# A change to a kernel

A Trainium2 kernel in Tile for eight cores. Each change is traced through the code before it is run; then its result is given, and at the end why.

## The inputs

From the reference program:

~~~python
D_MODEL = 1024
BATCH = 1
SEQ = 512
DEPTH = 2
N_MIXERS = 2
GDN_HEADS = 8
GDN_DK = 128
GDN_DV = 128
GDN_CONV = 4
GDN_CHUNK = 64
GDN_IN = 2 * GDN_HEADS * GDN_DK + 2 * GDN_HEADS * GDN_DV + 2 * GDN_HEADS
DSA_HEADS = 16
DSA_QK_DIM = 64
DSA_V_DIM = 64
DSA_Q_LORA = 256
DSA_KV_LORA = 256
IDX_HEADS = 8
IDX_DIM = 64
TOPK_MAX = 256
Q_BLOCK = 128
DSA_IN = DSA_Q_LORA + DSA_KV_LORA + IDX_DIM + IDX_HEADS
FFN_HIDDEN = -(-8 * D_MODEL // (3 * 256)) * 256
NORM_EPS = 1e-6
L2_EPS = 1e-6
kernel_name = "hybrid_gdn_dsa_sandwich_adaln_trunk"
~~~

The reference program's inputs, by name, type and shape, before any split over the cores:

~~~text
x: bfloat16 [1, 512, 1024]
c: bfloat16 [1, 1024]
ada_w: bfloat16 [2, 1024, 6144]
ada_b: bfloat16 [2, 6144]
norm_g: bfloat16 [2, 4, 1024]
ffn_w_in: bfloat16 [2, 1024, 5632]
ffn_w_out: bfloat16 [2, 2816, 1024]
gdn_w_in: bfloat16 [1, 1024, 4112]
gdn_conv_w: bfloat16 [1, 4, 3072]
gdn_a_log: bfloat16 [1, 8]
gdn_dt_bias: bfloat16 [1, 8]
gdn_norm_g: bfloat16 [1, 128]
gdn_w_out: bfloat16 [1, 1024, 1024]
dsa_w_in: bfloat16 [1, 1024, 584]
dsa_q_norm_g: bfloat16 [1, 256]
dsa_kv_norm_g: bfloat16 [1, 256]
dsa_w_uq: bfloat16 [1, 256, 1024]
dsa_w_uk: bfloat16 [1, 16, 64, 256]
dsa_w_uv: bfloat16 [1, 16, 256, 64]
dsa_w_qidx: bfloat16 [1, 256, 512]
dsa_kidx_ln_g: bfloat16 [1, 64]
dsa_kidx_ln_b: bfloat16 [1, 64]
dsa_w_out: bfloat16 [1, 1024, 1024]
~~~

## The kernel

This version passes the check below. Parts that the changes do not touch are left out, as marked.

~~~python
import numpy as np
import ml_dtypes
import concourse.bass as bass
from concourse import mybir
F32 = mybir.dt.float32
F16 = mybir.dt.float16
BF16 = mybir.dt.bfloat16
AF = mybir.ActivationFunctionType
ALU = mybir.AluOpType
AX = mybir.AxisListType
ALL = ("core_a", "core_b", "hbm")
GROUPS = [list(range(8))]
DEBUG = False
DBG = []
SZ = {}
NEG = -float(2.0 ** 100)
def input_shard_spec():
    return {
        "ffn_w_out": (None, ALL, None),
    }
def _tables():
    i = np.arange(128)
# ... lines 23 to 38 left out
        np.concatenate([ii, zz], axis=0), np.concatenate([zz, ii], axis=0),
# ... lines 40 to 50 left out
def kernel(tc, ins, outs):
    nc = tc.nc
    out = outs[0]
    PE, V, S, P, SY = nc.tensor, nc.vector, nc.scalar, nc.gpsimd, nc.sync
# ... lines 55 to 61 left out
    with contextlib.ExitStack() as st:
# ... lines 63 to 65 left out
        SHARE = {
# ... lines 67 to 79 left out
        def sb(shape, dt, name, pool=cp):
            if DEBUG:
                SZ[SHARE.get(name, name)] = int(np.prod(shape[1:])) * (4 if dt == F32 else 2)
            return pool.tile(shape, dt, name=name, tag=SHARE.get(name, name))
        def psum(shape, dt, name="ps"):
            return ps.tile(shape, dt, name=name, tag="bank", bufs=4)
        def psh(shape, dt, name="psh"):
            return ps.tile(shape, dt, name=name, tag="half", bufs=4)
        def dbg(name, ap, shape):
            if DEBUG:
                d = nc.dram_tensor("dbg_" + name, shape, F32)
                DBG.append("dbg_" + name)
                P.dma_start(out=d[:], in_=ap)
        def bc(ap, n):
            return ap.unsqueeze(2).to_broadcast([ap.shape[0], ap.shape[1], n])
        def bcm(ap, n):
            return ap.unsqueeze(1).to_broadcast([ap.shape[0], n, ap.shape[1]])
        NOSYNC = mybir.DependencyInfo(mybir.DependencyClass.NoSync, mybir.DependencyReason.DATA)
        chain = {}
        def load(eng, out, in_):
            i = eng.dma_start(out=out, in_=in_)
            k = id(eng)
            if k in chain:
                tc.add_manual_dep(i.ins, chain[k].ins.name, NOSYNC, reason="queue order")
            chain[k] = i
            return i
# ... lines 106 to 128 left out
        wg = sb([128, 8, 514], BF16, "wg")
# ... lines 130 to 136 left out
        P.dma_start(out=rows[76:78, :], in_=ins["dsa_q_norm_g"][0].rearrange("(k p) -> k p", p=128))
        P.dma_start(out=rows[78:80, :], in_=ins["dsa_kv_norm_g"][0].rearrange("(k p) -> k p", p=128))
        P.dma_start(out=rows[80:81, :], in_=ins["gdn_norm_g"][:, :])
# ... lines 140 to 149 left out
        wdi = sb([128, 8, 584], BF16, "wdi")
# ... lines 151 to 155 left out
        def load_wfi(l):
            src = ins["ffn_w_in"][l].rearrange("(k p) n -> p k n", p=128)
            for h in range(2):
                load(SY, wfi[l][:, :, h * 352:(h + 1) * 352], src[:, :, bass.ds(pid * 352 + h * 2816, 352)])
        def load_wfo(l):
            load(SY, wfo[l][:, 0:2, :], ins["ffn_w_out"][l, 0:256, :].rearrange("(k p) n -> p k n", p=128))
            load(SY, wfo[l][0:96, 2, :], ins["ffn_w_out"][l, 256:352, :])
        def loads_gated(after):
            V.tensor_copy(wg[0:1, 0, 0:512].rearrange("p (s c) -> p s c", c=128)[:, :, 0], after.to_broadcast([1, 4]))
            for s4 in (3, 1, 0, 2):
                load(SY, wg[:, :, s4 * 128:(s4 + 1) * 128], gw[:, :, bass.ds(pid * 128 + s4 * 1024, 128)])
            load(SY, c16[:], t16[:, 128:c16_np.shape[1]])
            load(SY, cb[:], tb[:])
            load(SY, cf[:], tf[:])
            load(SY, ada[0][:, :, 256:768], aw[0][:, :, bass.ds(pid * 512 + 2048, 512)])
            load(SY, ada[1][:], aw[1][:, :, bass.ds(pid * 768, 768)])
            load(SY, xo[:], ins["x"][0, bass.ds(pid * 64, 64), :])
            load_wfi(0)
        scr = sb([1, 4], F32, "scr")
        scr16 = sb([1, 4], F16, "scr16")
        def loads_gated2(after):
            load(SY, scr[:, 0:1], after)
            load(SY, wgo[:], ins["gdn_w_out"][0].rearrange("(h p) n -> p h n", p=128))
            load_wfo(0)
            load(SY, wdi[:], ins["dsa_w_in"][0].rearrange("(k p) n -> p k n", p=128))
        def loads_gated3(after):
            load(SY, scr16[:, 1:2], after)
            load(SY, cmask[:], tcm[bass.ds(pid * 128, 128), :])
            load(SY, wqi[:], ins["dsa_w_qidx"][0].rearrange("(k p) n -> p k n", p=128))
            load(SY, wdo[:], ins["dsa_w_out"][0].rearrange("(h p) n -> p h n", p=128))
            load_wfi(1)
            load(SY, wuq[:], ins["dsa_w_uq"][0].rearrange("(k p) n -> p k n", p=128))
        def loads_gated4(after):
            load(SY, scr16[:, 0:1], after)
            load_wfo(1)
            load(SY, wuk[:], ins["dsa_w_uk"][0].rearrange("(j e) d c -> (e d) j c", e=2))
            for ct in range(2):
                load(SY, wuv[:, ct, :, :], ins["dsa_w_uv"][0, :, ct * 128:(ct + 1) * 128, :].rearrange("h c v -> c h v"))
        id16 = id16t[:]
        def lmask(n):
            return c16[:, 128 * n:128 + 128 * n]
# ... lines 197 to 199 left out
        oneb = cba[:, 128:256]
# ... lines 201 to 209 left out
        def act_set(name):
            ld = S.preload_act_table_set(name)
            for u in cur["users"] + ([cur["load"]] if cur["load"] is not None else []):
                tc.add_manual_dep(ld.ins, u.ins.name, NOSYNC, reason="table order")
            cur["load"], cur["users"] = ld, []
        def act(*a, **kw):
            i = S.activation(*a, **kw)
            tc.add_manual_dep(i.ins, cur["load"].ins.name, NOSYNC, reason="table order")
            cur["users"].append(i)
            return i
        LNEXP, SILU = "natural_log_exp_and_others", "silu_and_others"
        act_set(LNEXP)
        def rsqrt(dst, src, scale, tmp):
            act(tmp, src, AF.Ln, bias=eps[0:src.shape[0], :], scale=scale)
            act(dst, tmp, AF.Exp, scale=-0.5)
# ... lines 225 to 228 left out
        ce = sb([128, 8], F32, "ce")
        act(ce[:], cT[:], AF.Exp, scale=-1.0)
        V.tensor_scalar(ce[:], ce[:], 1.0, None, ALU.add)
        V.reciprocal(ce[:], ce[:])
        cact = sb([128, 8], F16, "cact")
        lastc = V.tensor_tensor(cact[:], ce[:], cT[:], ALU.mult)
        def order(later, earlier):
            tc.add_manual_dep(later.ins, earlier.ins.name, NOSYNC, reason="issue order")
        def warm(rhs, n, after=None):
            wp_ = psh([128, 512], F32)
            for _ in range(n):
                i = PE.matmul(wp_[:], idb if rhs.dtype == BF16 else id16, rhs, start=True, stop=True)
                if after is not None:
                    order(i, after)
                after = i
            return after
        ssx = sb([128, 4], F32, "ssx")
        junk = sb([128, 1024], BF16, "junk")
# ... lines 247 to 250 left out
        for t in range(4):
            if t % 2 == 0:
                S.activation(junk[:], xr[:, t, :], AF.Square, accum_out=ssx[:, t:t + 1])
        sqv = V.tensor_tensor_reduce(junkv[:], xr[:, 1, :], xr[:, 1, :], 1.0, 0.0, ALU.mult, ALU.add, ssx[:, 1:2])
        order(sqv, lastc)
        def scales(i):
            t = 2 * i
            rsqrt(rx[:, t:t + 2], ssx[:, t:t + 2], 1.0 / 1024, tmp4[:, t:t + 2])
            for tt in (t, t + 1):
                V.tensor_scalar(dr[:, tt, :], id16, rx[:, tt:tt + 1], None, ALU.mult)
        scales(0)
        warm(xr[:, 0, 0:512], 3)
        mark = {}
        def ada_stage(name, cols):
            n = len(cols)
            mp = psh([128, n], F32)
            for j, (l, c) in enumerate(cols):
                for k in range(8):
                    last = PE.matmul(mp[:, j:j + 1], ada[l][:, k, c:c + 128], cact[:, k:k + 1], start=k == 0, stop=k == 7)
            if name == "a":
                warm(xr[:, 1, 0:512], 3, last)
            ml = sb([128, n], F32, f"ml{name}")
            cp_ = V.tensor_copy(ml[:], mp[:])
            mark[name] = cp_
            if name == "a":
                loads_gated(ml[0:1, 0:1])
                sqv3 = V.tensor_tensor_reduce(junkv[:], xr[:, 3, :], xr[:, 3, :], 1.0, 0.0, ALU.mult, ALU.add, ssx[:, 3:4])
                order(sqv3, cp_)
                scales(1)
            ma = sb([128, 8, n], F32, f"ma{name}")
            with tc.collective(replica_groups=GROUPS, shared_outs=[ma[:]], sems=1) as cc:
                (recv,) = cc.sems
                inc = cc.remote_dma_broadcast_einops(ma[:], ml[:], remote_sem=recv, repeat="R p f -> S p R f")
                cc.wait_inc(recv, inc, acquire=[ma[:]])
            return ma
        m0 = sb([128, 48], F32, "m0")
        m1 = sb([128, 48], F32, "m1")
        m0a = ada_stage("a", ((0, 0), (0, 128)))
        bps = psum([128, 96], BF16)
        PE.transpose(bps[:], brow[:], idb[0:96, 0:96])
        abT = sb([128, 96], F32, "abT")
        order(V.tensor_copy(abT[:], bps[:]), mark["a"])
        vps = psum([128, 128], BF16)
        PE.transpose(vps[:], rows[:], idb)
        vec = sb([128, 128], F32, "vec")
        V.tensor_copy(vec[:], vps[:])
        V.tensor_tensor(m0[:, 0:16], m0a[:].rearrange("p r j -> p (r j)"), abT[:, 0:16], ALU.add)
        A1 = sb([128, 8], F32, "A1")
        mark["A1"] = V.scalar_tensor_tensor(A1[:], m0[:, 8:16], 1.0, vec[:, 0:8], ALU.add, ALU.mult)
        SH1 = m0[:, 0:8]
        def mod_vectors(l, m, which):
            b0 = which * 24
            g_in = vec[:, l * 32 + which * 16:l * 32 + which * 16 + 8]
            g_out = vec[:, l * 32 + which * 16 + 8:l * 32 + which * 16 + 16]
            a = sb([128, 8], F32, f"A{l}{which}")
            V.scalar_tensor_tensor(a[:], m[:, b0 + 8:b0 + 16], 1.0, g_in, ALU.add, ALU.mult)
            g = sb([128, 8], F32, f"G{l}{which}")
            V.scalar_tensor_tensor(g[:], m[:, b0 + 16:b0 + 24], 1.0, g_out, ALU.add, ALU.mult)
            sh = sb([128, 8], F16, f"SH{l}{which}")
            V.tensor_copy(sh[:], m[:, b0:b0 + 8])
            return a, sh, g
        hT2 = [sb([128, 4, 512], F16, f"hT{i}") for i in range(2)]
        hT = [hT2[k // 4][:, k % 4, :] for k in range(8)]
        tps_ = [(psum if k % 2 else psh)([128, 512], F32) for k in range(8)]
        for i in range(2):
            for k in range(8):
                for t in (2 * i, 2 * i + 1):
                    PE.matmul(tps_[k][:, t * 128:(t + 1) * 128], xr[:, t, k * 128:(k + 1) * 128], dr[:, t, :], start=True, stop=True)
        for k in range(8):
            if k % 2 == 0:
                V.tensor_scalar(hT[k], tps_[k][:], A1[:, k:k + 1], SH1[:, k:k + 1], ALU.mult, ALU.add)
            else:
                S.activation(hT[k], tps_[k][:], AF.Identity, bias=SH1[:, k:k + 1], scale=A1[:, k:k + 1])
        def ffn_bias(l, SH):
            bp = psum([128, 6], F32)
            for i in range(6):
                off = (i % 2) * 352 + (i // 2) * 128
                m = 128 if i < 4 else 96
                for k in range(8):
                    PE.matmul(bp[0:m, i:i + 1], wfi[l][:, k, off:off + m], SH[:, k:k + 1], start=k == 0, stop=k == 7)
            bh = sb([128, 6], F32, f"bh{l}")
            S.activation(bh[:, 0:4], bp[:, 0:4], AF.Copy)
            S.activation(bh[0:96, 4:6], bp[0:96, 4:6], AF.Copy)
            return bh
        bap = psh([128, 4, 2], F32)
        for n in range(4):
            for k in range(8):
                PE.matmul(bap[:, n, :], hT[k][:, n * 128:(n + 1) * 128], wg[:, k, 512:514], start=k == 0, stop=k == 7)
        ba = sb([128, 4, 2], F32, "ba")
        V.tensor_copy(ba[:], bap[:])
        bT, aT = ba[:, :, 0], ba[:, :, 1]
        diag = sb([128, 12, 128], BF16, "diag")
        for i in (4, 5, 6, 7, 0, 1, 2, 3, 8, 9, 10, 11):
            P.tensor_scalar(diag[:, i, :], idb, vec[:, 64 + i:65 + i], 0.0, ALU.mult, ALU.add)
        up = sb([128, 3, 515], F16, "up")
        V.memset(up[:, :, 0:3], 0.0)
        sT = sb([128, 3, 512], F16, "sT")
        zp = psum([128, 512], F32)
        for k in range(8):
            PE.matmul(zp[:], wg[:, k, 384:512], hT[k], start=k == 0, stop=k == 7)
        zraw = sb([128, 512], F16, "zraw")
        V.tensor_copy(zraw[:], zp[:])
        cvs = {}
        def proj(sg, before=None):
            pp = psum([128, 512], F32)
            for k in range(8):
                PE.matmul(pp[:], wg[:, k, sg * 128:(sg + 1) * 128], hT[k], start=k == 0, stop=k == 7)
            i = V.tensor_copy(up[:, sg, 3:515], pp[:])
            if before is not None:
                order(i, before)
        def conv(sg):
            cv = psum([128, 512], F32)
            for j in range(4):
                PE.matmul(cv[:], diag[:, sg * 4 + j, :], up[:, sg, j:j + 512], start=j == 0, stop=j == 3)
            cvs[sg] = cv
        proj(1)
        lnb = sb([128, 4], F32, "lnb")
        act(lnb[:], bT, AF.Exp, scale=-1.0)
        beta = sb([128, 4], F32, "beta")
        V.tensor_scalar(beta[:], lnb[:], 1.0, None, ALU.add)
        V.reciprocal(beta[:], beta[:])
        hsf = sb([128, 2], F32, "hsf")
        order(V.tensor_copy(hsf[:], hsc[:]), mark["A1"])
        ealog = sb([128, 1], F32, "ealog")
        act(ealog[:], hsf[:, 0:1], AF.Exp)
        ya = sb([128, 4], F32, "ya")
        V.tensor_scalar(ya[:], aT, hsf[:, 1:2], None, ALU.add)
        yn = sb([128, 4], F32, "yn")
        V.scalar_tensor_tensor(yn[:], ya[:], -1.0, ya[:], ALU.mult, ALU.min)
        act(yn[:], yn[:], AF.Exp)
        act(yn[:], yn[:], AF.Ln, bias=1.0)
        V.scalar_tensor_tensor(yn[:], ya[:], 0.0, yn[:], ALU.max, ALU.add)
        gg = sb([128, 4], F32, "gg")
        V.tensor_scalar(gg[:], yn[:], ealog[:], -1.0, ALU.mult, ALU.mult)
        act_set(SILU)
        zs = sb([128, 512], F16, "zs")
        act(zs[:], zraw[:], AF.Silu)
        g16 = sb([128, 8], F16, "g16")
        V.tensor_copy(g16[:, 0:4], gg[:])
        V.tensor_tensor(g16[:, 4:8], gg[:], g16[:, 0:4], ALU.subtract)
        g32 = sb([128, 8], F32, "g32")
        V.tensor_copy(g32[:], g16[:])
        proj(0)
        conv(1)
        act(sT[:, 1, :], cvs[1][:], AF.Silu)
        conv(0)
        act(sT[:, 0, :], cvs[0][:], AF.Silu)
        act_set(LNEXP)
        bg = [sb([128, 4, 128], F16, f"bg{i}") for i in range(2)]
        for i in range(2):
            for n in range(4):
                V.tensor_scalar(bg[i][:, n, :], mB, g32[:, 4 * i + n:4 * i + n + 1], None, ALU.mult)
        dps = psh([128, 4, 128], F32)
        dtp = psh([128, 4, 128], F32)
        for n in range(4):
            for i in range(2):
                PE.matmul(dps[:, n, :], bg[i][:, n, :], mA, start=i == 0, stop=i == 1)
        PE.matmul(dtp[:], idb, bcm(negt, 4), start=True, stop=False, skip_group_check=True)
        for i in range(2):
            PE.matmul(dtp[:], mA, bg[i][:], start=False, stop=i == 1, skip_group_check=True)
        lnq = sb([128, 1], F32, "lnq")
        V.memset(lnq[:], -0.5 * float(np.log(128.0)))
        qkh = {}
        decT = sb([128, 4, 128], F16, "decT")
        dec = sb([128, 4, 128], F16, "dec")
        nbs = {}
        for sg in (1, 0):
            sqT = sb([128, 512], BF16, f"sqT{sg}")
            V.tensor_tensor(sqT[:], sT[:, sg, :], sT[:, sg, :], ALU.mult)
            nbs[sg] = psh([128, 512], F32)
            PE.matmul(nbs[sg][:], oneb, sqT[:], start=True, stop=True)
        def unit(sg, before=None):
            rt = sb([128, 512], F32, f"nrt{sg}")
            i = act(rt[:], nbs[sg][:], AF.Ln, bias=eps[:])
            if before is not None:
                order(i, before)
            rr = sb([128, 512], F16, f"nr{sg}")
            if sg == 1:
                i = act(rr[:], rt[:], AF.Exp, scale=-0.5)
            else:
                i = act(rr[:], rt[:], AF.Exp, scale=-0.5, bias=lnq[:])
            h = sb([128, 4, 128], F16, "khT" if sg == 1 else "qhT")
            j = V.tensor_tensor(h[:].rearrange("p a b -> p (a b)"), sT[:, sg, :], rr[:], ALU.mult)
            qkh[sg] = h
            return i, j
        ik, jk = unit(1)
        khT = qkh[1]
        kkp = psh([128, 4, 128], F32)
        for n in range(4):
            PE.matmul(kkp[:, n, :], khT[:, n, :], khT[:, n, :], start=True, stop=True)
        idec = act(dec[:], dps[:], AF.Exp)
        order(idec, ik)
        V.tensor_tensor(dec[:], dec[:], bc(beta[:], 128), ALU.mult)
        iq, jq = unit(0, idec)
        L = sb([128, 4, 128], F16, "L")
        LM = sb([128, 7, 4, 128], F16, "LM")
        X = sb([128, 4, 128], F16, "X0")
        Y = sb([128, 4, 128], F16, "Y0")
        for hf in range(2):
            sl = slice(2 * hf, 2 * hf + 2)
            V.tensor_tensor(L[:, sl], kkp[:, sl], dec[:, sl], ALU.mult)
            V.tensor_tensor(LM[:, 0, sl], L[:, sl], bcm(lmask(0), 2), ALU.mult)
            ix = V.tensor_tensor(X[:, sl], LM[:, 0, sl], bcm(id16, 2), ALU.add)
            yp = psh([128, 2, 128], F16)
            for n in (2 * hf, 2 * hf + 1):
                PE.transpose(yp[:, n - 2 * hf, :], X[:, n, :], id16)
            S.activation(Y[:, sl], yp[:], AF.Copy)
        for i in range(1, 7):
            lm_ = (V if i in (1, 2) else P).tensor_tensor(LM[:, i], L[:], bcm(lmask(i), 4), ALU.mult)
            if i == 1:
                ilm = lm_
        order(jq, ilm)
        act(decT[:], dtp[:], AF.Exp)
        proj(2, ilm)
        conv(2)
        grp = psum([128, 4, 128], F32)
        for i in range(2):
            PE.matmul(grp[:], oneb, bg[i][:], start=i == 0, stop=i == 1)
        egb = sb([128, 4, 128], F16, "egb")
        act(egb[:], grp[:], AF.Exp)
        gps = psh([128, 8], F32)
        for i in range(2):
            PE.matmul(gps[:, 0:4], mB, g16[:, 4 * i:4 * i + 4], start=i == 0, stop=i == 1)
        for i in range(2):
            PE.matmul(gps[:, 4:8], oneb, g16[:, 4 * i:4 * i + 4], start=i == 0, stop=i == 1)
        gc = sb([128, 8], F32, "gc")
        V.tensor_copy(gc[:], gps[:])
        eg = sb([128, 8], F32, "eg")
        act(eg[:], gc[:], AF.Exp)
        egr = sb([128, 4], F32, "egr")
        V.tensor_tensor(egr[:], gc[:, 4:8], gc[:, 0:4], ALU.subtract)
        act(egr[:], egr[:], AF.Exp)
        begs = sb([128, 4], F32, "begs")
        V.tensor_tensor(begs[:], beta[:], eg[:, 0:4], ALU.mult)
        vraw = sb([128, 512], F16, "vraw")
        V.tensor_copy(vraw[:], cvs[2][:])
        ve = sb([128, 512], F32, "ve")
        act(ve[:], vraw[:], AF.Exp, scale=-1.0)
        act(ve[:], ve[:], AF.Ln, bias=1.0)
        act(ve[:], ve[:], AF.Exp, scale=-1.0)
        P.tensor_tensor(sT[:, 2, :], vraw[:], ve[:], ALU.mult)
        qhT = qkh[0]
        mb = ada_stage("b", [(0, 256 + 128 * j) for j in range(4)] + [(1, 128 * j) for j in range(6)])
        loads_gated2(mb[0:1, 0, 0:1])
        def level(lev, X, Y):
            Xn = sb([128, 4, 128], F16, f"X{lev}")
            Yn = sb([128, 4, 128], F16, f"Y{lev}")
            Pn = sb([128, 4, 128], F16, f"P{lev}")
            last = lev == 6
            for n in range(4):
                p1 = psh([128, 128], F32)
                PE.matmul(p1[:], LM[:, lev, n, :], Y[:, n, :], start=True, stop=True)
                V.tensor_copy(Pn[:, n, :], p1[:])
                y1 = psum([128, 128], F32)
                PE.matmul(y1[:], id16, Y[:, n, :], start=True, stop=False)
                PE.matmul(y1[:], X[:, n, :], Pn[:, n, :], start=False, stop=True)
                S.activation(Yn[:, n, :], y1[:], AF.Copy)
                if not last:
                    x1 = psum([128, 128], F32)
                    PE.matmul(x1[:], id16, X[:, n, :], start=True, stop=False)
                    PE.matmul(x1[:], Pn[:, n, :], X[:, n, :], start=False, stop=True)
                    if n % 2 == 0:
                        V.tensor_copy(Xn[:, n, :], x1[:])
                    else:
                        S.activation(Xn[:, n, :], x1[:], AF.Copy)
            return Xn, Yn
        X, Y = level(1, X, Y)
        X, Y = level(2, X, Y)
        V.tensor_tensor(m0[:, 16:48].rearrange("p (r j) -> p r j", j=4), mb[:, :, 0:4], abT[:, 16:48].rearrange("p (r j) -> p r j", j=4), ALU.add)
        _, _, GA1 = mod_vectors(0, m0, 0)
        A2, SH2, GA2 = mod_vectors(0, m0, 1)
        kge = sb([128, 4, 128], F16, "kge")
        kd = sb([128, 4, 128], F16, "kd")
        vb = sb([128, 4, 128], F16, "vb")
        rkp = psh([128, 4, 128], F16)
        rvp = psh([128, 4, 128], F16)
        for n in range(4):
            PE.transpose(rkp[:, n, :], khT[:, n, :], id16)
            PE.transpose(rvp[:, n, :], sT[:, 2, n * 128:(n + 1) * 128], id16)
        X, Y = level(3, X, Y)
        kro = sb([128, 4, 128], F16, "kro")
        S.activation(kro[:], rkp[:], AF.Copy)
        vro = sb([128, 4, 128], F16, "vro")
        S.activation(vro[:], rvp[:], AF.Copy)
        P.tensor_tensor(kge[:], kro[:], bc(begs[:], 128), ALU.mult)
        P.tensor_tensor(vb[:], vro[:], bc(beta[:], 128), ALU.mult)
        P.tensor_tensor(kd[:], kro[:], bc(egr[:], 128), ALU.mult)
        X, Y = level(4, X, Y)
        qkp = psh([128, 4, 128], F32)
        for n in range(4):
            PE.matmul(qkp[:, n, :], khT[:, n, :], qhT[:, n, :], start=True, stop=True)
        atT = sb([128, 4, 128], F16, "atT")
        V.tensor_tensor(atT[:], qkp[:], decT[:], ALU.mult)
        qgT = sb([128, 4, 128], F16, "qgT")
        P.tensor_tensor(qgT[:], qhT[:], egb[:], ALU.mult)
        X, Y = level(5, X, Y)
        X, Y = level(6, X, Y)
        wtp = psh([128, 4, 128], F32)
        for n in range(1, 4):
            PE.matmul(wtp[:, n, :], kge[:, n, :], Y[:, n, :], start=True, stop=True)
        wT = sb([128, 4, 128], F16, "wT")
        S.activation(wT[:, 1:4, :], wtp[:, 1:4, :], AF.Copy, scale=-1.0)
        vn = sb([128, 4, 128], F16, "vn")
        S16 = [sb([128, 128], F16, f"S16_{n}") for n in range(4)]
        oT = sb([128, 8, 64], F16, "oT")
        oTf = oT[:].rearrange("p a b -> p (a b)")
        ops = {}
        def scan_out(n):
            cs = slice(n * 128, (n + 1) * 128)
            on = psum([128, 128], F32)
            PE.matmul(on[:], oneb, ops[n][:], start=True, stop=True)
            rot = sb([128, 128], F32, f"rot{n}")
            ro = sb([128, 128], F16, f"ro{n}")
            rsqrt(ro[:], on[:], 1.0 / 128, rot[:])
            (V if n == 3 else P).tensor_tensor(oTf[:, cs], oTf[:, cs], ro[:], ALU.mult)
        for n in range(4):
            cs = slice(n * 128, (n + 1) * 128)
            vp = psh([128, 128], F32)
            PE.matmul(vp[:], Y[:, n, :], vb[:, n, :], start=True, stop=n == 0)
            if n > 0:
                PE.matmul(vp[:], wT[:, n, :], S16[n - 1][:], start=False, stop=True)
            V.tensor_copy(vn[:, n, :], vp[:])
            if n < 3:
                sp = psh([128, 128], F32)
                lsp = PE.matmul(sp[:], kd[:, n, :], vn[:, n, :], start=True, stop=True)
                if n == 0:
                    V.tensor_copy(S16[0][:], sp[:])
                else:
                    V.scalar_tensor_tensor(S16[n][:], S16[n - 1][:], eg[:, 4 + n:5 + n], sp[:], ALU.mult, ALU.add)
            op = psh([128, 128], F32)
            if n > 0:
                PE.matmul(op[:], S16[n - 1][:], qgT[:, n, :], start=True, stop=False)
            PE.matmul(op[:], vn[:, n, :], atT[:, n, :], start=n == 0, stop=True)
            osq = sb([128, 128], BF16, f"osq{n}")
            S.activation(osq[:], op[:], AF.Square)
            V.scalar_tensor_tensor(oTf[:, cs], op[:], vec[:, 80:81], zs[:, cs], ALU.mult, ALU.mult)
            ops[n] = osq
            if n > 0:
                scan_out(n - 1)
        scan_out(3)
        oAll = sb([128, 8, 64], F16, "oAll")
        V.tensor_tensor(m1[:].rearrange("p (r j) -> p r j", j=6), mb[:, :, 4:10], abT[:, 48:96].rearrange("p (r j) -> p r j", j=6), ALU.add)
        A3, SH3, GA3 = mod_vectors(1, m1, 0)
        A4, SH4, GA4 = mod_vectors(1, m1, 1)
        wds = sb([128, 8, 584], F16, "wds")
        shb = sb([128, 8, 128], F16, "shb")
        with tc.collective(replica_groups=GROUPS, shared_outs=[oAll[:]], sems=1) as cc:
            (recv,) = cc.sems
            inc = cc.remote_dma_broadcast_einops(oAll[:], oT[:], remote_sem=recv, rearrange="R p S f -> S p R f")
            cc.wait_inc(recv, inc, acquire=[oAll[:]])
        def proj_out(w, src):
            yps = [psum([128, 4, 64], F32) for _ in range(2)]
            for d in range(8):
                for h in range(8):
                    PE.matmul(yps[d // 4][:, d % 4, :], w[:, h, d * 128:(d + 1) * 128], src[:, h, :], start=h == 0, stop=h == 7)
            return yps
        def colsum_rsqrt(sq, name):
            sp = psh([128, 64], F32)
            for d in range(8):
                last = PE.matmul(sp[:], oneb, sq[:, d, :], start=d == 0, stop=d == 7)
            r = sb([128, 64], F16, "r_" + name)
            t = sb([128, 64], F32, "rt_" + name)
            rsqrt(r[:], sp[:], 1.0 / 1024, t[:])
            return r, last
        def row_stage(yps, xin, GA, name, idle=5, A=None):
            sq = sb([128, 8, 64], BF16, "sq")
            t = sb([128, 8, 64], F16, "rs_t")
            for i in range(2):
                S.activation(sq[:, 4 * i:4 * i + 4], yps[i][:], AF.Square)
            for i in range(2):
                V.tensor_tensor(t[:, 4 * i:4 * i + 4], yps[i][:], bc(GA[:, 4 * i:4 * i + 4], 64), ALU.mult)
            r, last = colsum_rsqrt(sq, "y")
            if idle:
                warm(sq[:].rearrange("p a b -> p (a b)"), idle, last)
            if name == "b":
                xd = sb([128, 8, 2, 64], F16, "xT_b")
                xn = xd[:, :, 0, :]
            else:
                xn = sb([128, 8, 64], BF16 if name == "d" else F16, "xT_" + name)[:]
            first = None
            if A is not None:
                xa = sb([128, 8, 64], F16, "xa")
            for i in range(2):
                sl = slice(4 * i, 4 * i + 4)
                lt = V.tensor_tensor(t[:, sl], t[:, sl], bcm(r[:], 4), ALU.mult)
                last = V.tensor_tensor(xn[:, sl], t[:, sl], xin[:, sl], ALU.add)
                if first is not None and i == 1:
                    order(lt, first)
                if A is not None:
                    first = V.tensor_tensor(xa[:, sl], xn[:, sl], bc(A[:, sl], 64), ALU.mult)
                else:
                    first = last
            if name == "d":
                return xn
            if name == "b":
                S.activation(xd[:, :, 1, :], xn, AF.Copy)
            sq2 = sb([128, 8, 64], BF16, "sq2")
            order(V.tensor_tensor(sq2[:], xn, xn, ALU.mult), first)
            if name == "b":
                return xn, xd, sq2
            r2, last = colsum_rsqrt(sq2, "x")
            return xn, xa, r2, sq2, last
        def ffn(l, x, r2, bh, meanwhile):
            hall = sb([128, 2, 8, 4, 64], F16, "hall")
            rall = sb([128, 8, 64], F16, "rall")
# ... lines 656 to 690 left out
            def out_mm(d, js):
                if d not in yp:
                    yp[d] = (psum if d % 2 == 0 else psh)([128, 8, 64], F32)
                for j in js:
                    m = 128 if j < 2 else 96
                    PE.matmul(yp[d][:], wfo[l][0:m, j, d * 128:(d + 1) * 128], ac[0:m, j, :], start=j == 0, stop=j == 2)
            for d in range(4):
                out_mm(d, (0, 1))
            for d in range(8):
                out_mm(d, (2,) if d < 4 else (0, 1, 2))
                i = 0 if d < 4 else 1 if d < 7 else 2
                dst = ys[i][:, :, d - pieces[i][0], :]
                if d == 7:
                    V.tensor_copy(dst[:, 0:4], yp[d][:, 0:4])
                    S.activation(dst[:, 4:8], yp[d][:, 4:8], AF.Copy)
                elif d % 2 == 0:
                    V.tensor_copy(dst, yp[d][:])
                else:
                    S.activation(dst, yp[d][:], AF.Copy)
            with tc.collective(replica_groups=GROUPS, shared_outs=[y[:] for y in yr], sems=3) as cc:
                incs = []
# ... lines 712 to 715 left out
                for i in range(3):
                    cc.wait_inc(cc.sems[i], incs[i], acquire=[yr[i][:]])
            ysum = [psum([128, 4, 64], F32) for _ in range(2)]
            for i, (d0, n) in enumerate(pieces):
                for r in range(8):
                    PE.matmul(ysum[d0 // 4][:, d0 % 4:d0 % 4 + n, :], id16, yr[i][:, r, :, :], start=r == 0, stop=r == 7)
            return ysum
        xT = sb([128, 8, 64], F16, "xT0")
        tp = psh([128, 8, 64], BF16)
        for k in range(8):
            PE.transpose(tp[:, k, :], xo[:, k * 128:(k + 1) * 128], idb[0:64, 0:64])
        V.tensor_copy(xT[:], tp[:])
        bh0 = ffn_bias(0, SH2)
        V.tensor_copy(shb[:], bc(SH3[:], 128))
        yps = proj_out(wgo, oAll)
        x1, xa1, r1, _, last1 = row_stage(yps, xT, GA1, "a", idle=0, A=A2)
        dbg("x1", x1, [128, 8, 64])
        shift = {}
        def dsa_shift():
            sp1 = psum([64, 328], F32)
            sp2 = psh([128, 328], F32)
            for k in range(8):
                order(PE.matmul(sp2[:], shb[:, k, :], wdi[:, k, 256:584], start=k == 0, stop=k == 7), last1)
            for k in range(8):
                order(PE.matmul(sp1[:, 0:256], shb[:, k, 0:64], wdi[:, k, 0:256], start=k == 0, stop=k == 7), last1)
            shift[1] = sb([64, 256], F32, "shift1")
            shift[2] = sb([128, 328], F32, "shift2")
            S.activation(shift[1][:], sp1[:, 0:256], AF.Copy)
            S.activation(shift[2][:], sp2[:], AF.Copy)
        def wds_fold():
            for k in range(8):
                P.tensor_scalar(wds[:, k, :], wdi[:, k, :], A3[:, k:k + 1], 1.0, ALU.mult, ALU.mult)
        yps = ffn(0, xa1, r1, bh0, lambda: (dsa_shift(), wds_fold()))
        x2, x2d, sq2 = row_stage(yps, x1, GA2, "b")
        dbg("x2", x2, [128, 8, 64])
        p2 = psum([128, 328], F32)
        p1 = psum([64, 256], F32)
        rcp = psh([128, 1], F32)
        for hf in range(2):
            for d in range(8):
                PE.matmul(rcp[64 * hf:64 * hf + 64, :], sq2[:, d, :], oneb[:, 0:1], start=d == 0, stop=d == 7)
        for k in range(8):
            PE.matmul(p2[:], x2d[:, k].rearrange("p e t -> p (e t)"), wds[:, k, 256:584], start=k == 0, stop=k == 7)
        for k in range(8):
            last = PE.matmul(p1[:], x2[:, k, :], wds[:, k, 0:256], start=k == 0, stop=k == 7)
        r2c = sb([128, 1], F32, "r2c")
        r2ct = sb([128, 1], F32, "r2ct")
        rsqrt(r2c[:], rcp[:], 1.0 / 1024, r2ct[:])
        rows2 = sb([128, 328], F32, "rows2")
        V.scalar_tensor_tensor(rows2[0:64, 0:256], p2[0:64, 0:256], r2c[0:64, :], shift[2][0:64, 0:256], ALU.mult, ALU.add)
        ckr = rows2[0:64, 0:256]
        ssd = sb([64, 2], F32, "ssd")
# ... lines 768 to 776 left out
        S.activation(junk[0:64, 0:256], ckr, AF.Square, accum_out=ssd[:, 0:1])
        V.scalar_tensor_tensor(rows2[:, 256:328], p2[:, 256:328], r2c[:], shift[2][:, 256:328], ALU.mult, ALU.add)
        kir = rows2[0:64, 256:320]
        V.bn_stats(bst[:], kir)
        V.bn_aggr(mv[:], bst[:])
        rsqrt(rd[:, 0:1], ssd[:, 0:1], 1.0 / 256, rdt[:, 0:1])
        act(rkt[:], mv[:, 1:2], AF.Ln, bias=eps[0:64, :])
        lastk = act(rk[:], rkt[:], AF.Exp, scale=-0.5)
        kic = sb([64, 128], F32, "kic")
# ... lines 786 to 832 left out
        for j in range(4):
            lp = (psum if j % 2 else psh)([128, 512], F32)
            PE.matmul(lp[:], qib[:, j, :], kva[:, 2, :, :], start=True, stop=True)
            R = sb([128, 512], F16, f"R{j}")
# ... lines 837 to 866 left out
        def s1(j):
            spps[j] = psum([128, 512], F32)
            for ct in range(2):
                PE.matmul(spps[j][:], qlT[:, ct, j, :], kva[:, ct, :, :], start=ct == 0, stop=ct == 1)
# ... lines 871 to 913 left out
        yps = psh([128, 8, 64], F32)
# ... lines 915 to 918 left out
        def s2(j):
            nm = sb([128, 1], F32, f"nm{j}")
            sj = sb([128, 512], F32, f"sj{j % 3}")
            V.tensor_tensor_reduce(sj[:], spps[j][:], mk[:], 1.0, 3.0e38, ALU.add, ALU.min, nm[:])
            sm = sb([128, 1], F32, f"sm{j}")
            p = sb([128, 512], F16, f"p{j % 3}")
            act(p[:], sj[:], AF.Exp, bias=nm[:], scale=-1.0, accum_out=sm[:])
            V.reciprocal(sm[:], sm[:])
            V.tensor_scalar(p[:], p[:], sm[:], None, ALU.mult)
            ps_p[j] = p
        def s3a(j):
            p = ps_p[j]
            ptp = psh([128, 4, 128], F16)
            for kt in range(4):
                PE.transpose(ptp[:, kt, :], p[:, kt * 128:(kt + 1) * 128], id16)
            ps_t[j] = sb([128, 4, 128], F16, f"pT{j % 3}")
            V.tensor_copy(ps_t[j][:], ptp[:])
        def s3b(j):
            pT = ps_t[j]
            olp = psh([128, 2, 128], F32)
            for ct in range(2):
                for kt in range(4):
                    PE.matmul(olp[:, ct, :], kvr[:, kt, ct * 128:(ct + 1) * 128], pT[:, kt, :], start=kt == 0, stop=kt == 3)
            ps_o[j] = sb([128, 2, 128], F16, f"olT{j % 3}")
            S.activation(ps_o[j][:], olp[:], AF.Copy)
        def s3c(j):
            olT = ps_o[j]
            ovp = psh([128, 128], F32)
            for ct in range(2):
                PE.matmul(ovp[:], wuv[:, ct, 2 * j:2 * j + 2, :].rearrange("p e v -> p (e v)"), olT[:, ct, :], start=ct == 0, stop=ct == 1)
            V.tensor_copy(doT[0:64, j, :], ovp[0:64, 0:64])
            S.activation(doT[64:128, j, :], ovp[64:128, 64:128], AF.Copy)
        def s4(j):
            for d in range(8):
                PE.matmul(yps[:, d, :], wdo[:, j, d * 128:(d + 1) * 128], doT[:, j, :], start=False, stop=j == 7, skip_group_check=True)
# ... lines 954 to 963 left out
        yps = ffn(1, xa3, r3, bh1, lambda: warm(sq3[:].rearrange("p a b -> p (a b)"), 4, last3))
# ... lines 965 to 984 left out
~~~

## The check

Each version is built for the chip and then run in the instruction-level simulator with its race detector on. The run must end, and the outputs must be finite and agree with the reference within bounds. A version can fail by a data race, a semaphore race, a deadlock, NaN or inf, wrong values, a read of memory that it has not written, or a refusal by the build. The simulator fills memory that was never written with NaN and refuses most reads of bytes that still belong to an earlier tile. Tile gives a tile its slot at its first write; tiles of one tag take their slots in the order in which the code first writes them, while other ready work may be reordered; a deadlock over slots is found when the kernel is built.

## Change 1, to the kernel above

~~~diff
--- before.py
+++ after.py
@@ -261,14 +261,18 @@
         scales(0)
         warm(xr[:, 0, 0:512], 3)
         mark = {}
-        def ada_stage(name, cols):
+        mps = {}
+        def ada_mv(name, cols):
             n = len(cols)
-            mp = psh([128, n], F32)
+            mp = mps[name] = psh([128, n], F32)
             for j, (l, c) in enumerate(cols):
                 for k in range(8):
                     last = PE.matmul(mp[:, j:j + 1], ada[l][:, k, c:c + 128], cact[:, k:k + 1], start=k == 0, stop=k == 7)
             if name == "a":
                 warm(xr[:, 1, 0:512], 3, last)
+        def ada_ag(name):
+            mp = mps[name]
+            n = mp.shape[1]
             ml = sb([128, n], F32, f"ml{name}")
             cp_ = V.tensor_copy(ml[:], mp[:])
             mark[name] = cp_
@@ -285,7 +289,8 @@
             return ma
         m0 = sb([128, 48], F32, "m0")
         m1 = sb([128, 48], F32, "m1")
-        m0a = ada_stage("a", ((0, 0), (0, 128)))
+        ada_mv("a", ((0, 0), (0, 128)))
+        m0a = ada_ag("a")
         bps = psum([128, 96], BF16)
         PE.transpose(bps[:], brow[:], idb[0:96, 0:96])
         abT = sb([128, 96], F32, "abT")
@@ -351,17 +356,21 @@
         zraw = sb([128, 512], F16, "zraw")
         V.tensor_copy(zraw[:], zp[:])
         cvs = {}
-        def proj(sg, before=None):
-            pp = psum([128, 512], F32)
-            for k in range(8):
-                PE.matmul(pp[:], wg[:, k, sg * 128:(sg + 1) * 128], hT[k], start=k == 0, stop=k == 7)
-            i = V.tensor_copy(up[:, sg, 3:515], pp[:])
-            if before is not None:
-                order(i, before)
+        pps = {}
+        def proj(sg, ks=range(8)):
+            if sg not in pps:
+                pps[sg] = psum([128, 512], F32)
+            for k in ks:
+                i = PE.matmul(pps[sg][:], wg[:, k, sg * 128:(sg + 1) * 128], hT[k], start=k == 0, stop=k == 7)
+                if pps.get("last") is not None:
+                    order(i, pps["last"])
+                pps["last"] = i
+            if 7 in ks:
+                V.tensor_copy(up[:, sg, 3:515], pps[sg][:])
         def conv(sg):
             cv = psum([128, 512], F32)
             for j in range(4):
-                PE.matmul(cv[:], diag[:, sg * 4 + j, :], up[:, sg, j:j + 512], start=j == 0, stop=j == 3)
+                pps["conv"] = PE.matmul(cv[:], diag[:, sg * 4 + j, :], up[:, sg, j:j + 512], start=j == 0, stop=j == 3)
             cvs[sg] = cv
         proj(1)
         lnb = sb([128, 4], F32, "lnb")
@@ -400,6 +409,22 @@
         for i in range(2):
             for n in range(4):
                 V.tensor_scalar(bg[i][:, n, :], mB, g32[:, 4 * i + n:4 * i + n + 1], None, ALU.mult)
+        lnq = sb([128, 1], F32, "lnq")
+        V.memset(lnq[:], -0.5 * float(np.log(128.0)))
+        qkh = {}
+        decT = sb([128, 4, 128], F16, "decT")
+        dec = sb([128, 4, 128], F16, "dec")
+        nbs = {}
+        def norm2(sg):
+            sqT = sb([128, 512], BF16, f"sqT{sg}")
+            V.tensor_tensor(sqT[:], sT[:, sg, :], sT[:, sg, :], ALU.mult)
+            nbs[sg] = psh([128, 512], F32)
+            pps["last"] = PE.matmul(nbs[sg][:], oneb, sqT[:], start=True, stop=True)
+        pps["last"] = pps["conv"]
+        proj(2, range(0, 4))
+        norm2(1)
+        proj(2, range(4, 8))
+        norm2(0)
         dps = psh([128, 4, 128], F32)
         dtp = psh([128, 4, 128], F32)
         for n in range(4):
@@ -408,17 +433,6 @@
         PE.matmul(dtp[:], idb, bcm(negt, 4), start=True, stop=False, skip_group_check=True)
         for i in range(2):
             PE.matmul(dtp[:], mA, bg[i][:], start=False, stop=i == 1, skip_group_check=True)
-        lnq = sb([128, 1], F32, "lnq")
-        V.memset(lnq[:], -0.5 * float(np.log(128.0)))
-        qkh = {}
-        decT = sb([128, 4, 128], F16, "decT")
-        dec = sb([128, 4, 128], F16, "dec")
-        nbs = {}
-        for sg in (1, 0):
-            sqT = sb([128, 512], BF16, f"sqT{sg}")
-            V.tensor_tensor(sqT[:], sT[:, sg, :], sT[:, sg, :], ALU.mult)
-            nbs[sg] = psh([128, 512], F32)
-            PE.matmul(nbs[sg][:], oneb, sqT[:], start=True, stop=True)
         def unit(sg, before=None):
             rt = sb([128, 512], F32, f"nrt{sg}")
             i = act(rt[:], nbs[sg][:], AF.Ln, bias=eps[:])
@@ -442,6 +456,10 @@
         order(idec, ik)
         V.tensor_tensor(dec[:], dec[:], bc(beta[:], 128), ALU.mult)
         iq, jq = unit(0, idec)
+        conv(2)
+        vraw = sb([128, 512], F16, "vraw")
+        S.activation(vraw[:], cvs[2][:], AF.Copy)
+        ada_mv("b", [(0, 256 + 128 * j) for j in range(4)] + [(1, 128 * j) for j in range(6)])
         L = sb([128, 4, 128], F16, "L")
         LM = sb([128, 7, 4, 128], F16, "LM")
         X = sb([128, 4, 128], F16, "X0")
@@ -461,8 +479,31 @@
                 ilm = lm_
         order(jq, ilm)
         act(decT[:], dtp[:], AF.Exp)
-        proj(2, ilm)
-        conv(2)
+        qhT = qkh[0]
+        mb = ada_ag("b")
+        loads_gated2(mb[0:1, 0, 0:1])
+        def level(lev, X, Y):
+            Yn = sb([128, 4, 128], F16, f"Y{lev}")
+            Pn = sb([128, 4, 128], F16, f"P{lev}")
+            if X is None:
+                Xn = sb([128, 4, 128], F16, f"X{lev}")
+            for n in range(4):
+                p1 = psh([128, 128], F32)
+                PE.matmul(p1[:], LM[:, lev, n, :], Y[:, n, :], start=True, stop=True)
+                V.tensor_copy(Pn[:, n, :], p1[:])
+                if X is None:
+                    x1 = psum([128, 128], F16)
+                    PE.transpose(x1[:], Y[:, n, :], id16)
+                    if n % 2 == 0:
+                        S.activation(Xn[:, n, :], x1[:], AF.Copy)
+                    else:
+                        V.tensor_copy(Xn[:, n, :], x1[:])
+                y1 = psum([128, 128], F32)
+                PE.matmul(y1[:], id16, Y[:, n, :], start=True, stop=False)
+                PE.matmul(y1[:], (Xn if X is None else X)[:, n, :], Pn[:, n, :], start=False, stop=True)
+                S.activation(Yn[:, n, :], y1[:], AF.Copy)
+            return Yn
+        Y = level(1, X, Y)
         grp = psum([128, 4, 128], F32)
         for i in range(2):
             PE.matmul(grp[:], oneb, bg[i][:], start=i == 0, stop=i == 1)
@@ -482,40 +523,11 @@
         act(egr[:], egr[:], AF.Exp)
         begs = sb([128, 4], F32, "begs")
         V.tensor_tensor(begs[:], beta[:], eg[:, 0:4], ALU.mult)
-        vraw = sb([128, 512], F16, "vraw")
-        V.tensor_copy(vraw[:], cvs[2][:])
         ve = sb([128, 512], F32, "ve")
         act(ve[:], vraw[:], AF.Exp, scale=-1.0)
-        act(ve[:], ve[:], AF.Ln, bias=1.0)
-        act(ve[:], ve[:], AF.Exp, scale=-1.0)
-        P.tensor_tensor(sT[:, 2, :], vraw[:], ve[:], ALU.mult)
-        qhT = qkh[0]
-        mb = ada_stage("b", [(0, 256 + 128 * j) for j in range(4)] + [(1, 128 * j) for j in range(6)])
-        loads_gated2(mb[0:1, 0, 0:1])
-        def level(lev, X, Y):
-            Xn = sb([128, 4, 128], F16, f"X{lev}")
-            Yn = sb([128, 4, 128], F16, f"Y{lev}")
-            Pn = sb([128, 4, 128], F16, f"P{lev}")
-            last = lev == 6
-            for n in range(4):
-                p1 = psh([128, 128], F32)
-                PE.matmul(p1[:], LM[:, lev, n, :], Y[:, n, :], start=True, stop=True)
-                V.tensor_copy(Pn[:, n, :], p1[:])
-                y1 = psum([128, 128], F32)
-                PE.matmul(y1[:], id16, Y[:, n, :], start=True, stop=False)
-                PE.matmul(y1[:], X[:, n, :], Pn[:, n, :], start=False, stop=True)
-                S.activation(Yn[:, n, :], y1[:], AF.Copy)
-                if not last:
-                    x1 = psum([128, 128], F32)
-                    PE.matmul(x1[:], id16, X[:, n, :], start=True, stop=False)
-                    PE.matmul(x1[:], Pn[:, n, :], X[:, n, :], start=False, stop=True)
-                    if n % 2 == 0:
-                        V.tensor_copy(Xn[:, n, :], x1[:])
-                    else:
-                        S.activation(Xn[:, n, :], x1[:], AF.Copy)
-            return Xn, Yn
-        X, Y = level(1, X, Y)
-        X, Y = level(2, X, Y)
+        P.tensor_scalar(ve[:], ve[:], 1.0, None, ALU.add)
+        P.tensor_tensor(sT[:, 2, :], vraw[:], ve[:], ALU.divide)
+        Y = level(2, None, Y)
         V.tensor_tensor(m0[:, 16:48].rearrange("p (r j) -> p r j", j=4), mb[:, :, 0:4], abT[:, 16:48].rearrange("p (r j) -> p r j", j=4), ALU.add)
         _, _, GA1 = mod_vectors(0, m0, 0)
         A2, SH2, GA2 = mod_vectors(0, m0, 1)
@@ -527,24 +539,27 @@
         for n in range(4):
             PE.transpose(rkp[:, n, :], khT[:, n, :], id16)
             PE.transpose(rvp[:, n, :], sT[:, 2, n * 128:(n + 1) * 128], id16)
-        X, Y = level(3, X, Y)
+        Y = level(3, None, Y)
         kro = sb([128, 4, 128], F16, "kro")
-        S.activation(kro[:], rkp[:], AF.Copy)
+        for n in range(2):
+            S.activation(kro[:, 2 * n:2 * n + 2], rkp[:, 2 * n:2 * n + 2], AF.Copy)
         vro = sb([128, 4, 128], F16, "vro")
-        S.activation(vro[:], rvp[:], AF.Copy)
+        for n in range(2):
+            S.activation(vro[:, 2 * n:2 * n + 2], rvp[:, 2 * n:2 * n + 2], AF.Copy)
         P.tensor_tensor(kge[:], kro[:], bc(begs[:], 128), ALU.mult)
         P.tensor_tensor(vb[:], vro[:], bc(beta[:], 128), ALU.mult)
         P.tensor_tensor(kd[:], kro[:], bc(egr[:], 128), ALU.mult)
-        X, Y = level(4, X, Y)
+        Y = level(4, None, Y)
         qkp = psh([128, 4, 128], F32)
         for n in range(4):
             PE.matmul(qkp[:, n, :], khT[:, n, :], qhT[:, n, :], start=True, stop=True)
         atT = sb([128, 4, 128], F16, "atT")
-        V.tensor_tensor(atT[:], qkp[:], decT[:], ALU.mult)
+        for n in range(4):
+            V.tensor_tensor(atT[:, n], qkp[:, n], decT[:, n], ALU.mult)
         qgT = sb([128, 4, 128], F16, "qgT")
         P.tensor_tensor(qgT[:], qhT[:], egb[:], ALU.mult)
-        X, Y = level(5, X, Y)
-        X, Y = level(6, X, Y)
+        Y = level(5, None, Y)
+        Y = level(6, None, Y)
         wtp = psh([128, 4, 128], F32)
         for n in range(1, 4):
             PE.matmul(wtp[:, n, :], kge[:, n, :], Y[:, n, :], start=True, stop=True)
@@ -555,10 +570,12 @@
         oT = sb([128, 8, 64], F16, "oT")
         oTf = oT[:].rearrange("p a b -> p (a b)")
         ops = {}
-        def scan_out(n):
+        def scan_out(n, after=None):
             cs = slice(n * 128, (n + 1) * 128)
             on = psum([128, 128], F32)
-            PE.matmul(on[:], oneb, ops[n][:], start=True, stop=True)
+            i = PE.matmul(on[:], oneb, ops[n][:], start=True, stop=True)
+            if after is not None:
+                order(i, after)
             rot = sb([128, 128], F32, f"rot{n}")
             ro = sb([128, 128], F16, f"ro{n}")
             rsqrt(ro[:], on[:], 1.0 / 128, rot[:])
@@ -568,7 +585,7 @@
             vp = psh([128, 128], F32)
             PE.matmul(vp[:], Y[:, n, :], vb[:, n, :], start=True, stop=n == 0)
             if n > 0:
-                PE.matmul(vp[:], wT[:, n, :], S16[n - 1][:], start=False, stop=True)
+                lsp = PE.matmul(vp[:], wT[:, n, :], S16[n - 1][:], start=False, stop=True)
             V.tensor_copy(vn[:, n, :], vp[:])
             if n < 3:
                 sp = psh([128, 128], F32)
@@ -586,7 +603,7 @@
             V.scalar_tensor_tensor(oTf[:, cs], op[:], vec[:, 80:81], zs[:, cs], ALU.mult, ALU.mult)
             ops[n] = osq
             if n > 0:
-                scan_out(n - 1)
+                scan_out(n - 1, lsp)
         scan_out(3)
         oAll = sb([128, 8, 64], F16, "oAll")
         V.tensor_tensor(m1[:].rearrange("p (r j) -> p r j", j=6), mb[:, :, 4:10], abT[:, 48:96].rearrange("p (r j) -> p r j", j=6), ALU.add)
@@ -612,6 +629,20 @@
             t = sb([128, 64], F32, "rt_" + name)
             rsqrt(r[:], sp[:], 1.0 / 1024, t[:])
             return r, last
+        shift = {}
+        def dsa_shift(w, after):
+            if w == 2:
+                sp2 = psum([128, 328], F32)
+                for k in range(8):
+                    order(PE.matmul(sp2[:], shb[:, k, :], wdi[:, k, 256:584], start=k == 0, stop=k == 7), after)
+                shift[2] = sb([128, 328], F32, "shift2")
+                S.activation(shift[2][:], sp2[:], AF.Copy)
+            else:
+                sp1 = psum([64, 256], F32)
+                for k in range(8):
+                    order(PE.matmul(sp1[:], shb[:, k, 0:64], wdi[:, k, 0:256], start=k == 0, stop=k == 7), after)
+                shift[1] = sb([64, 256], F32, "shift1")
+                S.activation(shift[1][:], sp1[:], AF.Copy)
         def row_stage(yps, xin, GA, name, idle=5, A=None):
             sq = sb([128, 8, 64], BF16, "sq")
             t = sb([128, 8, 64], F16, "rs_t")
@@ -620,6 +651,8 @@
             for i in range(2):
                 V.tensor_tensor(t[:, 4 * i:4 * i + 4], yps[i][:], bc(GA[:, 4 * i:4 * i + 4], 64), ALU.mult)
             r, last = colsum_rsqrt(sq, "y")
+            if name == "a":
+                dsa_shift(2, last)
             if idle:
                 warm(sq[:].rearrange("p a b -> p (a b)"), idle, last)
             if name == "b":
@@ -730,22 +763,10 @@
         yps = proj_out(wgo, oAll)
         x1, xa1, r1, _, last1 = row_stage(yps, xT, GA1, "a", idle=0, A=A2)
         dbg("x1", x1, [128, 8, 64])
-        shift = {}
-        def dsa_shift():
-            sp1 = psum([64, 328], F32)
-            sp2 = psh([128, 328], F32)
-            for k in range(8):
-                order(PE.matmul(sp2[:], shb[:, k, :], wdi[:, k, 256:584], start=k == 0, stop=k == 7), last1)
-            for k in range(8):
-                order(PE.matmul(sp1[:, 0:256], shb[:, k, 0:64], wdi[:, k, 0:256], start=k == 0, stop=k == 7), last1)
-            shift[1] = sb([64, 256], F32, "shift1")
-            shift[2] = sb([128, 328], F32, "shift2")
-            S.activation(shift[1][:], sp1[:, 0:256], AF.Copy)
-            S.activation(shift[2][:], sp2[:], AF.Copy)
         def wds_fold():
             for k in range(8):
                 P.tensor_scalar(wds[:, k, :], wdi[:, k, :], A3[:, k:k + 1], 1.0, ALU.mult, ALU.mult)
-        yps = ffn(0, xa1, r1, bh0, lambda: (dsa_shift(), wds_fold()))
+        yps = ffn(0, xa1, r1, bh0, lambda: (dsa_shift(1, last1), wds_fold()))
         x2, x2d, sq2 = row_stage(yps, x1, GA2, "b")
         dbg("x2", x2, [128, 8, 64])
         p2 = psum([128, 328], F32)
~~~

### Trace

1. Hunks in order.
   - `ada_stage` is split into `ada_mv` (PSUM tag "half", matmuls) and `ada_ag` (copy, collective). `mps` carries the tile between them.
   - Stage "a" calls both halves back to back.
   - `proj` gains `ks`, a dictionary `pps` and an issue chain; `conv` records its last matmul.
   - `norm2` replaces the `sqT`/`nbs` loop; `proj(2)` runs in two halves around it, before `dps`/`dtp`.
   - `conv(2)`, `vraw` (now on S) and `ada_mv("b")` move before `L`.
   - `ada_ag("b")` and a rewritten `level` come before `grp`; `level(1)` runs there.
   - The V path's sigmoid becomes one Exp, a Pool add and a Pool divide.
   - Levels 2 to 6 get X by transposing Y.
   - `kro`, `vro` and `atT` are written in pieces; `scan_out` takes an order.
   - `dsa_shift` is split: part 2 goes into row stage "a", part 1 stays in the ffn callback. Both use tag "bank".

2. The split `ada_stage`. Does `ada_ag` see the same bytes? `mp = mps[name]` is the tile written by `ada_mv`, and `n = mp.shape[1]` is 2 for "a" and 10 for "b". For "b", j runs 0 to 9, each with k 0 to 7 and start at k=0. Columns sharing a bank are finished one at a time, so a later start clears bits only after the earlier column has its full sum. `V.tensor_copy(ml[:], mp[:])` reads all 10 columns. The weights come from `loads_gated`, gated on stage "a" alone, so PE waits for nothing later.

3. `proj` and its chain. `proj(1)` has no earlier "last", so k=0 is free and k=1 to 7 follow one another. `proj(0)` continues after it. `pps["last"] = pps["conv"]` is the fourth matmul of `conv(0)`, then `proj(2, 0..3)` follows. `norm2(1)` replaces "last", and `proj(2, 4..7)` follows that norm matmul. The integer keys 0, 1, 2 do not collide with "last" and "conv". Does the foreign matmul break the open group? `pp2` is in "bank" and `nbs[1]` in "half", so they are different banks and its start clears nothing of `pp2`; the Trainium skill limits the clearing to the output's own bank. The copy to `up[:, 2, 3:515]` is emitted only when `7 in ks`, after k=7. `up[:, :, 0:3]` was memset.

4. Is there a cycle in the chain? `nbs[1]` needs `sqT1`, then `sT[:, 1]`, then the Silu of `cvs[1]`; `conv(1)` needs `proj(1)` only. Every order edge of this chain points to an instruction already written. No cycle.

5. "bank" slots (4): zp, pp1, pp0, cv1 fill them; cv0 takes a slot when zp has been copied, pp2 when pp1 has, cv2 when pp0 or a conv tile has been read. `vraw` frees cv2 before level 1. Then y1 tiles of level 1 (n=0 to 3), grp, and in level 2 x1, y1 pairs, each read right after. At no point are five held with a needed read blocked.

6. "half" slots (4): nbs1, nbs0, dps, dtp fill them. `kkp` needs one: the Ln in `unit(1)` frees nbs1, and `khT` follows that anyway. `mp` for "b" comes next: dps is freed by `idec`, nbs0 by `unit(0)`'s Ln ordered after `idec`. Neither needs `mp`. Then yp for hf=0 takes the other. Held: dtp, kkp, mp, yp0. yp1 needs one freed: `S.activation(Y[:, sl], yp[:], AF.Copy)` frees yp0, and it needs only X's transposes. After that decT frees dtp, `ml` frees mp, kkp goes after L's second half. p1 of level 1 has room. Could `order(jq, ilm)` close a loop? `ilm` needs L, which needs kkp and dec; `jq` yields only `qhT`, read at `qkp` and `qgT`. No.

7. `level` arithmetic. Is the transposed X right? The old updates were Y' = Y + XᵀP and X' = X + PᵀX. If X = Yᵀ, then X' = (Y')ᵀ, and X0 with its transpose Y0 start so. For level 2, X2 = transpose of Y1, which is what the old code held. The transpose is F16 into F16 PSUM with 128 contiguous columns, legal for the transpose form. The Trainium skill warns of odd counts and stepped outputs; neither occurs. All four blocks of `Xn` are written, S for n=0 and 2, V for n=1 and 3, before the matching y1 matmul reads that block. Level 1 uses X0 and creates no Xn. Level 6 now needs X6 and writes it itself.

8. Pool arithmetic. `ve = exp(-v)`, then +1, then `vraw / ve`, which equals v times sigmoid. `vraw`, `ve` and `sT` are SBUF, so Pool touches no PSUM. The denominator is at least 1, so no zero division. Is `ALU.divide` accepted on Pool, and `P.tensor_scalar` with op1 None? Other printed Pool `tensor_scalar` lines give two operations, such as `1.0, ALU.mult, ALU.mult`, while V uses None freely. The Trainium skill does not list Pool ALU operations, so this stays a residual build risk without a finding. Two Pool instructions work on the same 128 partitions, so each core reads its own share, and Tile waits for the writer.

9. `vraw` and table sets. `S.activation(vraw[:], cvs[2][:], AF.Copy)` is outside `act`; Copy is filler in every set per the Trainium skill. The Exp for `ve` is under LNEXP, set before `bg`. `beta`, `eg` and `egr` keep their writers before `kge`, `vb` and `kd`.

10. Pieces: `kro[:, 0:2]` and `[:, 2:4]` cover four blocks; so does `vro`; `atT[:, n]` for n=0 to 3 covers all. rkp and rvp hold two half slots through level 3, leaving two for p1, which V frees.

11. `scan_out(n - 1, lsp)`: n=1 and 2 use the `sp` matmul, n=3 the `vp` matmul with wT; all are earlier in code and independent of `on`. No cycle.

12. `dsa_shift`. In stage "a", yps hold two bank slots, sp2 a third; bp of `ffn_bias` is freed by its copies. `shb` is written by `V.tensor_copy(shb[:], bc(SH3[:], 128))` before row stage "a", and `wdi` by `loads_gated2`. 328 fp32 is 1312 bytes, within a bank. `shift[1]` is [64, 256] and `shift[2]` [128, 328], matching their later reads; `last1` exists when the callback is built. The callback's place in `ffn` is left out.

13. Shared SBUF tags: the SHARE lines are left out, so the longer lives of `vraw` and `shift2` and the newly written X6 cannot be checked against their tag mates.

14. Weighing: no certain fault. Residual risks are Pool's divide or single-operation form at build and an unseen shared tag. The riskiest new access is `mp` "b", held across the yp tiles; `S.activation(Y[:, sl], yp[:], AF.Copy)` recycles the slot and closes it. The forecast is a pass.

Verdict before the run: it passes the check (chance of passing: 75 in 100).

### Result

The version was refused by the build.

~~~text
AssertionError: tensor_tensor on nc.gpsimd: divide with in0 dt.float16, in1 dt.float32 and out dt.float16 has no Pool-engine datapath: with a floating-point out the Pool engine runs only pow, or add, subtract and mult on floating-point inputs (neuron-cc: NCC_IBIR766 "the Pool engine only supports pow/add/subtract/mult for float TensorTensor", or NCC_IXCG966 / NCC_IXCG083 when in0 is a 32- or 64-bit integer); use nc.vector.tensor_tensor
~~~

## Trying a fix

The build refuses `P.tensor_tensor(sT[:, 2, :], vraw[:], ve[:], ALU.divide)`, the line that change 1 put in place of a Pool multiply. In the message in0 is `vraw` (float16), in1 is `ve` (float32) and out is `sT` (float16). With a floating-point out, Pool has add, subtract, mult and pow, but no divide. Step 8 left this operation as an open risk. A repair has to form `vraw / (1 + exp(-vraw))` without a Pool divide. `V.reciprocal` in place on the float32 `ve`, as `beta` and `ce` use it, leaves Pool the multiply of the passing version, with the same operands and dtypes. No other printed Pool line divides; the preceding Pool add raised no message.

~~~diff
--- before.py
+++ after.py
@@ -527,5 +527,6 @@
         act(ve[:], vraw[:], AF.Exp, scale=-1.0)
         P.tensor_scalar(ve[:], ve[:], 1.0, None, ALU.add)
-        P.tensor_tensor(sT[:, 2, :], vraw[:], ve[:], ALU.divide)
+        V.reciprocal(ve[:], ve[:])
+        P.tensor_tensor(sT[:, 2, :], vraw[:], ve[:], ALU.mult)
         Y = level(2, None, Y)
         V.tensor_tensor(m0[:, 16:48].rearrange("p (r j) -> p r j", j=4), mb[:, :, 0:4], abT[:, 16:48].rearrange("p (r j) -> p r j", j=4), ALU.add)
~~~

The reciprocal of `1 + exp(-v)` is the sigmoid, and the Pool multiply is the passing version's own, so the message must go. No tile is added; Tile makes Vector wait for the Pool add and Pool wait for Vector. The build stopped at the divide, so later parts are untested: transposed X in levels 2 to 6, `X6`, the longer-lived `vraw` and `shift2` with unseen tag mates, and the moved `sp2`. The PSUM counts hold, so a pass is likelier. Chance of passing: 80 in 100.

The patched version passed the check.

The run confirms the diagnosis for the check: with the Pool divide gone, the build and the simulator accept the rest of change 1, though the patched version was not run on a chip. The patch cures the fault for the check. It gives up the single Pool division for an extra Vector instruction and a handoff between the engines. The message itself names `nc.vector.tensor_tensor`, which no run tested with this divide.

## Why change 1 failed

The rule that decides the case is in the message: a Pool `tensor_tensor` with a floating-point output has a short list of operations, and divide is not on it, whatever the values or the order of events. Before the change the line was protected by being a multiply: Ln and Exp on the scalar engine had already turned 1 + exp(-v) into its inverse.

On a chip. The build refuses this version, so no program exists and nothing reaches a chip.

The trace in hindsight. Step 8 asked the right question, "Is `ALU.divide` accepted on Pool", but left the matter as "a residual build risk without a finding", and step 14 then forecast a pass. The printed kernel gave a warning: every printed Pool `tensor_tensor` before the change uses `ALU.mult`, and quotients are formed by `V.reciprocal`, followed by a multiply for `sm`, or through Ln and Exp on the scalar engine, as for `ve`. Among the printed lines, divide was the only ALU operation new to that engine. Usage alone does not prove a refusal; the rule itself is in the message.

Step 8's other doubt, `P.tensor_scalar` with `None`, is in the patched version, which passed, so it was no fault for the check.

Step 4 says that `conv(1)` needs `proj(1)` only. It also reads `diag`, which Pool writes from `vec` and which depends on nothing in the chain, so the finding of no cycle stands.

To carry over. When a change gives a Pool `tensor_tensor` a new ALU operation, check that operation against what the Pool engine runs for those dtypes: with a floating-point output, the message allows only pow, or add, subtract and mult on floating-point inputs, so a divide cannot stay on Pool; here it is rewritten as a reciprocal on the Vector engine and a multiply on Pool.
